# A change to a kernel

A Trainium2 kernel in raw Bass. Each change is traced through the code before it is run; then its result is given, and at the end why.

## The inputs

From the reference program:

~~~python
D_MODEL = 1024
BATCH = 1
SEQ = 256
DEPTH = 2
GRID_W = 64
CTX_LEN = 256
HEAD_DIM = 64
MIX_WIDTH = D_MODEL
A_HEADS = MIX_WIDTH // (2 * HEAD_DIM)
A_WIDTH = A_HEADS * HEAD_DIM
DECAY_LORA = 64
ICLR_LORA = 64
GATE_LORA = 128
B_HEADS = MIX_WIDTH // (2 * HEAD_DIM)
B_KV_HEADS = 2
WINDOW = 128
BLOCK = 128
C_HEADS = MIX_WIDTH // (2 * HEAD_DIM)
NA_KH = 8
NA_KW = 16
NA_QC = 16
NA_KC = 32
D_HEADS = MIX_WIDTH // (2 * HEAD_DIM)
D_KV_HEADS = 2
D_FF = 4 * D_MODEL
ROPE_BASE = 10000.0
NORM_EPS = 1e-6
GN_EPS = 64e-5
NEG_INF = -1e30
ATTN_SCALE = HEAD_DIM ** -0.5
N_EVEN = (DEPTH + 1) // 2
N_ODD = DEPTH // 2
A_IN = 3 * A_WIDTH + 2 * DECAY_LORA + 2 * ICLR_LORA + GATE_LORA
B_IN = (B_HEADS + 2 * B_KV_HEADS) * HEAD_DIM
C_IN = 3 * C_HEADS * HEAD_DIM
D_IN = (D_HEADS + 2 * D_KV_HEADS) * HEAD_DIM
EVEN_IN = A_IN + B_IN
ODD_IN = C_IN + D_IN
DEPTH_2 = 1
NSA_HEADS = 8
NSA_KV_GROUPS = 2
NSA_GROUP = NSA_HEADS // NSA_KV_GROUPS
NSA_HEAD_DIM = 64
ROPE_THETA = 500000.0
def setup_inputs(seed=0):
    out = dict(first_inputs(seed))
    for name, value in second_inputs(seed + 1).items():
        if name != "x":
            out[name + "_2"] = value
    return out
def setup_inputs(seed=0):
    import zlib
    import numpy as np
    out = dict(_drawn_inputs(seed))
    spreads = {}
    factors = {'a_w2': 8.0,
     'a_a0': 4.377,
     'a_gn_w': 3.195,
     'a_gn_b': 6.48,
     'b_sink': 8.0,
     'd_q_gain': 8.0,
     'd_k_gain': 8.0,
     'norm_mix_w_2': 4.207,
     'cmp_pe_k_2': 64.0,
     'cmp_pe_v_2': 64.0,
     'ret_gn_w_2': 8.0,
     'norm_ffn_w_2': 13.117,
     'ffn_conv_b_2': 26.881,
     'norm_final_w_2': 7.788,
     'c_rpb': 3.006}
    for name, (base, spread) in spreads.items():
        noise = np.random.default_rng([zlib.crc32(name.encode()), seed]).standard_normal(out[name].shape)
        drawn = base * np.exp(spread * noise) if base else spread * noise
        out[name] = jnp.asarray(drawn.astype(out[name].dtype))
    for name, factor in factors.items():
        out[name] = (out[name] * factor).astype(out[name].dtype)
    return out
~~~

## The kernel

This version passes the check below. Parts that the changes do not touch are left out, as marked.

~~~python
def program(nc, I, C, out):
    import math
    import concourse.bass as bass
    from concourse import mybir
    from contextlib import ExitStack
    F32, F32R = mybir.dt.float32, mybir.dt.float32r
    ALU = mybir.AluOpType
    ACT = mybir.ActivationFunctionType
    AX = mybir.AxisListType
    MUL, ADD, SUB, MAX = ALU.mult, ALU.add, ALU.subtract, ALU.max
    ctx = ExitStack()
    AREA = 53200
    WIN = []
# ... lines 14 to 21 stand in the diff
            self.of, self.value = None, 0
    class Count:
        def __init__(self, name):
            self.h, self.n = ctx.enter_context(nc.semaphore(name)), 0
        def tick(self, *points, by=1):
            self.n += by
            for p in points:
                p.of, p.value = self, self.n
            return self.h, by
        def now(self):
            p = Point()
            p.of, p.value = self, self.n
            return p
    class Stub:
        def then_inc(self, sem, by):
            return self
        def matmul(self, *a, **k):
            return self
        def wait_ge(self, sem, value):
            return self
        transpose = activation = tensor_tensor = tensor_scalar = scalar_tensor_tensor = tensor_copy = matmul
        reciprocal = tensor_reduce = memset = dma_start = tensor_tensor_scan = matmul
    class Line:
        def __init__(self, name):
            self.done = Count(name)
            self.e, self.seen = None, {}
        def begin(self, e):
            self.e, self.seen, self.done.n = e, {}, 0
        def tick(self, *points):
            return self.done.tick(*points)
        def last(self):
            return self.done.now()
        def mark(self, point):
            point.of, point.value = self.done, self.done.n
        def wait_ge(self, *points):
            if isinstance(self.e, Stub):
                return
            far = {}
            for p in points:
                if p is not None and p.value > max(self.seen.get(p.of, 0), far.get(p.of, 0)):
                    far[p.of] = p.value
                assert p is None or p.of is not None
            for c, v in far.items():
                self.e.wait_ge(c.h, v)
                self.seen[c] = v
    pe, ve, sc, gp, sp = Line("tensor_done"), Line("vector_done"), Line("scalar_done"), Line("pool_done"), Line("sync_done")
    ENG = [pe, ve, sc, gp]
    table = {}
    def at(*key):
        return table.setdefault(key, Point())
    loads = []
    def landing(name):
        c = Count("landed_" + name)
        loads.append(c)
        return c
    def stage(name):
        return [at("stage", name, q) for q in ENG]
    top = [0]
    def sb(*shape):
        n = 1
        for x in shape:
            n *= x
        a = arena[:, top[0]:top[0] + n]
        top[0] += n
        assert top[0] <= AREA, top[0]
        if len(shape) == 2:
            a = a.rearrange("p (a b) -> p a b", a=shape[0])
        elif len(shape) == 3:
            a = a.rearrange("p (a b c) -> p a b c", a=shape[0], b=shape[1])
        return a
    def sb_within(n):
        if top[0] // 2048 != (top[0] + n - 1) // 2048:
            top[0] = (top[0] + 2047) // 2048 * 2048
        return sb(n)
    def sb_aligned(*shape):
# ... lines 97 to 111 stand in the diff
    xt_at = top[0]
    XT, XH = sb(8, 512), sb(8, 512)
    X = Pair(XH, XT)
    NSLOT = 4
    RING = [sb(2048) for _ in range(NSLOT)]
    ring_top = top[0]
    HIGH = [sb(2048) for _ in range(3)]
    RING += HIGH
    high_top = top[0]
    h_at = top[0]
    H = sb(4, 1024)
    gb_at = top[0]
    GB = sb(2, 1024)
    VC = sb(512)
    MOD = [sb(48, 2), sb(48, 2)]
    DER = sb(8, 8, 2)
    SSQ = sb(4, 2)
    RS = sb(4, 4)
    DIAG = extra[:, 2048:2560].rearrange("p (a b) -> p a b", a=4)
    SV = sb(8, 32)
    arow = [sb(256), sb(256)]
    sel = sb(2)
    tiny = sb(64)
    eps, eps_gn, spare_root = [tiny[:, i:i + 1] for i in (63, 62, 61)]
    ident = sb(128)
    bones = sb(128)
    JUNK = extra[:, 2560:3584]
    plan = []
    def step(*a):
        plan.append(a)
    class Use:
        def __init__(self, b, before):
            self.b, self.before, self.full, self.empty = b, before, Point(), Point()
    idle = [(b, None) for b in banks]
    uses = {}
    def take(*key):
        assert idle, "no bank"
        b, before = idle.pop(0)
        assert key not in uses, key
        uses[key] = Use(b, before)
    def give(*key):
        u = uses[key]
        idle.append((u.b, u.empty))
    def bank(*key):
        return uses[key]
# ... lines 157 to 166 stand in the diff
            self.slot = live[ring_at[0] % len(live)]
            ring_at[0] += 1
            self.ap = RING[self.slot]
            self.parts = parts(self.ap)
# ... lines 171 to 178 stand in the diff
    def chunk(key, parts, n, nk, whole=False):
        w = chunks[key] = Chunk(key, parts, n, nk, whole)
        v = w.ap[:, 0:n].rearrange("p (k f) -> p k f", k=nk)
        step("load", key)
        if whole:
            w.v, w.ready = v, w.landed
        else:
            w.v = Pair(w.high.rearrange("p (k f) -> p k f", k=nk), v)
            if early[0] is None:
                step("split", key)
            else:
                plan.insert(early[0], ("split", key))
        here()
    def here():
        early[0] = len(plan)
    def cols(key, W, c0, n, k0=0, nk=8, whole=False):
        src = W[k0 * 128:(k0 + nk) * 128, c0:c0 + n].rearrange("(k p) f -> p k f", p=128)
        chunk(key, lambda r: [(r[:, 0:nk * n].rearrange("p (k f) -> p k f", k=nk), src)], nk * n, nk, whole)
    def cols_of(key, W, pieces, nk=8):
        tot = sum(n for _, n in pieces)
        def parts(r):
            v = r[:, 0:nk * tot].rearrange("p (k f) -> p k f", k=nk)
            col, res = 0, []
            for c0, n in pieces:
                res.append((v[:, :, col:col + n], W[0:nk * 128, c0:c0 + n].rearrange("(k p) f -> p k f", p=128)))
                col += n
            return res
        chunk(key, parts, nk * tot, nk)
    def run(*gens):
        gens, over = list(gens), object()
        while gens:
            for g in list(gens):
                if next(g, over) is over:
                    gens.remove(g)
    def advance(gens):
        over = object()
        return [g for g in gens[::-1] if next(g, over) is not over][::-1]
    def staggered_(gens):
        going, gens = [], list(gens)
        while gens or going:
            if gens:
                going.append(gens.pop(0))
            going = advance(going)
            yield
    def staggered(gens):
        run(staggered_(gens))
    def slowed(g):
        for x in g:
            yield
            yield
    def by(n, g):
        for i, x in enumerate(g):
            if i % n == n - 1:
                yield x
    mark = top[0]
    VR = [sb(128) for _ in range(4)]
    place, row, pairs = {}, 0, []
    def vec(name, ap):
        nonlocal row
        n = ap.shape[0]
        place[name] = (row, n)
        done_ = 0
        while done_ < n:
            m = min(n - done_, 128 - row % 128)
            pairs.append((VR[row // 128][row % 128:row % 128 + m, :], ap[done_:done_ + m, :]))
            row += m
            done_ += m
    def rows(ap):
        return ap.rearrange("(n q) -> n q", q=128)
    def both(g):
        r, n = row, I[g].shape[1] // 128
# ... lines 250 to 256 left out
    assert row == 128
# ... lines 258 to 273 left out
    for g in ("d_q_gain", "d_k_gain"):
        place[g] = (row, 1)
        for a in range(2):
            pairs.append((VR[row // 128][row % 128:row % 128 + 1, a * 64:a * 64 + 64], I[g]))
        row += 1
    assert row <= 512
    pairs.append((bones, C["bones"]))
# ... lines 281 to 285 left out
    def mod(i, s):
        cols(("mod", i, s), I["w_ada"][i], s * 256, 256, whole=True)
        take("mod", i, s)
        order_of_mod.append((i, s))
# ... lines 290 to 308 left out
    def normed(T, k, before=None):
# ... lines 310 to 337 left out
        d = 4 + 2 * i + (part == 5)
        for s in range(streams):
            spreads["gate", i, part, s] = (lambda k, s=s: DER[:, d, k, s:s + 1], GB[:, s, :], [at("gate", i, part), *ends])
            yield from spread_(("gate", i, part, s))
    outs = {}
    class Out:
        def __init__(self, parts, x, ntok, O, points, ready, add, gate, then):
            self.parts, self.x, self.ntok, self.O, self.points, self.ready = parts, x, ntok, O, points, ready
            self.add, self.gate, self.then = add, gate, then
    trailing = []
    def fours(W, k0, nk, x0=0):
        return [(W, k0 + k, x0 + k, min(4, nk - k)) for k in range(0, nk, 4)]
    def out_proj(name, parts, x, ntok, O, points=(), ready=None, add=False, gate=False, then=()):
        outs[name] = Out(parts, x, ntok, O, points, ready, add, gate, then)
        for c in range(2):
            if c and (then or not gate):
                step("root table")
            for m in range(ntok):
                take("out", name, c, m)
            for y, (W, k0, x0, nk) in enumerate(parts):
                cols(("out", name, c, y), W, c * 512, 512, k0, nk)
                if c == 0 or y < len(parts) - 2:
                    step("out", name, c, y, tuple(range(ntok)))
                elif y == len(parts) - 1:
                    for m in range(ntok):
                        step("out", name, c, y - 1, (m,))
                        if then and m > 1:
                            next(then[m - 2])
                        step("out", name, c, y, (m,))
                        if then and m > 1:
                            next(then[m - 2])
                            next(then[m - 2])
                        step("out block", name, c, m)
                        give("out", name, c, m)
                        if then:
                            last = then[m - 1] if m == ntok - 1 else iter(())
                            next(last, None)
                            for _ in range(3):
                                next(then[m])
                                next(last, None)
            if c == 0:
                for m in range(ntok):
                    step("out block", name, c, m)
                    give("out", name, c, m)
        trailing[:] = then[-1:]
        if ntok == 2:
            trail()
    def trail(n=3):
        for _ in range(n):
            for g in trailing:
                next(g, None)
    at_x = lambda i: (lambda f, s: DER[:, i, f, s:s + 1], lambda f, s: MOD[i][:, f, s:s + 1])
    ff_x = lambda i, d: (lambda f, s: DER[:, d, f, s:s + 1], lambda f, s: MOD[i][:, 24 + f, s:s + 1])
    gain_of = {}
    def gains(i, g, part, d):
        gain_of[d] = (i, g, part)
        step("gain", d)
    step("first columns")
    take("vc", 0)
    step("vc 0")
    give("vc", 0)
    step("silu")
    step("root table")
    norms["m0"] = Norm(*at_x(0), None, [at("h", 0)], [at("gain", 0)])
    tiles = [normed("m0", k) for k in range(4)]
    step("load h", 0)
    for n, _ in enumerate(modulation(0, 0, 8)):
        step("more columns", n)
        if n == 5:
            for g in tiles * 3:
                next(g)
# ... lines 409 to 415 stand in the diff
    top[0] = mark
    gains(0, "g_pre_mix", 1, 0)
    staggered(tiles)
    xr = x_ready("m0", range(4))
    m_layer = top[0]
    OT_e = sb_aligned(8, 512)
    m_out = top[0]
    pA = sb(15, 512)
    m_b = top[0]
    qB = sb(4, 512)
    kB = sb(2, 512)
    vB = sb(4, 128)
    PT0 = GB[:, 0, 0:512]
    Rx_e, cosx_e, sinx_e = sb(128), sb(256), sb(256)
    wmask = sb_within(512).rearrange("p (a b) -> p a b", a=2)
    identb = sb_within(128)
    snk = sb(8)
    mu0 = sb(15)
    step("even start")
    W_e = I["w_in_even"][0]
    even_x = xr
    for j in range(4):
        if j % 2 == 0:
            cols(("qB", j // 2), W_e, 1920 + j * 128, 256)
        if j == 0:
            take("qB", 0)
            take("qB", 1)
            step("qB first")
        if j > 1:
            take("qB", j)
        step("qB", j)
        give("qB", j)
    cols(("kB",), W_e, 2432, 128)
    take("kB")
    step("kB")
    give("kB")
    cols(("vB",), W_e, 2560, 128)
    take("vB", 0)
    step("vB", 0)
    give("vB", 0)
    take("vB", 1)
    step("vB", 1)
    give("vB", 1)
    one = sb(128)
    snkb = sb(8)
    take("sink")
    step("sink")
    give("sink")
    step("round masks")
    rot_tmp = sb(256)
    sets = {}
    HALVES = [(0, 64), (64, 128)]
    class Attention:
        def __init__(self, items, points, more):
            self.items, self.points = items, points
            gb = GB.rearrange("p a b -> p (a b)")
            tiles = [gb[:, i * 512:i * 512 + 512] for i in range(4)] + [more[:, i * 512:i * 512 + 512] for i in range(4)]
            self.NP, self.NT, self.lag = 4, 3, 3
            self.P = [tiles[2 * i:2 * i + 2] for i in range(4)]
            self.PT = [[extra[:, i * 512:i * 512 + 512] for i in (2 * j, 2 * j + 1)] for j in range(3)]
            self.st = sb(4, 16)
        def stat(self, i, which, n):
            return self.st[:, i % 4, 4 * which:4 * which + n]
    def attend(S, ready=lambda i: True):
        a = sets[S]
        items, lag, open_ = a.items, a.lag, None
        for i in range(len(items) + lag + 1):
            if 0 <= i - lag < len(items):
                for h in range(2):
                    take("turned", S, i - lag, h)
                step("turn p", S, i - lag)
# ... lines 487 to 542 left out
    for pair in range(4):
        g = pair // 2
        for t, n in ((0, 512), (256, 256)):
            for qt in range(2):
                c = t + qt * 128
                items.append(dict(
# ... lines 549 to 577 left out
    for _ in range(LANES):
# ... lines 579 to 583 left out
        lanes.append(z)
    wide = [extra[:, i * 1024:i * 1024 + 1024] for i in range(3)]
# ... lines 586 to 595 left out
    Zb = extra[:, 3072:3328].rearrange("p (a b c) -> p a b c", a=2, b=2)
    ka1 = spare_or_new(4)
    PNs = [sb(2, 8) for _ in range(4)]
    step("recurrence start")
# ... lines 600 to 650 left out
    def lane(n, queue):
        for _ in range(4 * n):
            yield
        while queue:
            u = queue.pop(0)
# ... lines 656 to 683 left out
            step("prep decay", p, d)
            yield
            step("prep exps", p, d)
            yield
            step("prep scale", p, d)
            yield
            step("prep last", p, d)
            prepared.add((p, d))
            yield
        step("prep rk", p)
        yield
        take("bonus", p)
        step("prep bonus", p)
        give("bonus", p)
    def preparing(first):
        yield from first
        for p in range(1, 4):
            while p > 1 and not all((p - 2, d, h) in finished for d in range(2) for h in range(2)):
                yield
            yield from prepare(p)
    def chain(p):
        for i in range(1, 8):
            while not all((p, d, order[d][i] // NCH) in finished for d in range(2)):
                yield
            if i < 7:
                take("z", p, i)
            take("zy", p, i)
            step("chain", p, i)
            if i < 7:
                give("z", p, i)
            give("zy", p, i)
            yield
        chained.add(p)
        take("mean", p)
        step("gn mean", p)
        give("mean", p)
        yield
        step("gn squares", p)
        yield
        take("var", p)
        step("gn var", p)
        give("var", p)
        yield
        for i in range(4):
            step("gn recip", p, i)
            if i % 2:
                yield
        take("gate", p)
        step("gn out", p)
        give("gate", p)
    def units_of(p):
        return [at("unit free", p, d, h) for d in range(2) for h in range(2)]
    pending = []
    now = prepare(0)
    while (0, 0) not in prepared:
        next(now)
    left = iter([(0, i) for i in range(16, 24)] + [(1, i) for i in range(24)])
    def conditions():
        for i, f in left:
            mod(i, f)
            yield
            turn_row(i, f)
            yield
    work = [(p, d, h) for p in range(4) for h in (1, 0) for d in range(2)]
    def chaining():
        for p in range(3):
            yield from chain(p)
    run(*[lane(n, work) for n in range(LANES)], preparing(now), chaining(), conditions())
    step("end", "units")
    pending = [chain(3)]
    step("gate", 0, 2)
# ... lines 755 to 761 stand in the diff
    def others():
        for k in FIRST[:7]:
            step("part o", k)
            yield
    assert all(a.offset % AREA >= high_top and not gb_at <= a.offset % AREA < gb_at + 2048 for a in [g2s, *[x for y in (ET, FF, RT) for b in y for x in b]])
    run(*pending, others(), slowed(gate_rows_(0, 2, 2, stage("units"))))
    step("part o last")
    step("end", "recurrence")
# ... lines 770 to 775 stand in the diff
             then=[normed("f0", k, True) for k in range(4)])
    xr = x_ready("f0", range(4))
    step("end", "mix0")
    top[0] = m_layer
    gains(1, "g_pre_mix", 1, 2)
    ffs = {}
    def ffn(i, ntok, xr, T, norm_gain, norm_shift, points):
        n = ntok * 128
        nt = 8192 // n
        F = ffs[i] = Buffers()
        F.n, F.nt, F.xr, F.start = n, nt, xr, points
        F.h1 = Pair(sb_aligned(nt, n), sb_aligned(nt, n))
        F.O = sb(ntok, 1024)
        step("gate", i, 5)
        for part in range(32 // nt):
            if part:
                step("end", ("ff1 read", i))
            later = []
            for j in range(nt):
                first = n == 512 and part == 0 and j < 4
                if j % 2 == 0 and not (first and j):
                    for y in (0, 1) if first else (j // 2,):
                        cols(("ff1", i, part, y), I["w_ff1"][i], (part * nt + 2 * y) * 128, 256)
                if first and j == 0:
                    for f in range(4):
                        take("ff1", i, 0, f)
                    step("ff1 half", i, 0, (0, 1, 2))
                    trail(1)
                    step("ff1 half", i, 0, (3,))
                    trail()
                    step("ff1 half", i, 1, (0, 1, 2, 3))
                if not first:
                    take("ff1", i, part, j)
                step("ff1", i, part, j)
                give("ff1", i, part, j)
                later.append(j)
                if len(later) > 2:
                    step("ff1 part", i, part, later.pop(0))
                if part == 0 and j == 3:
                    run(gate_rows_(i, 5, ntok // 2, []))
            for j in later:
                step("ff1 part", i, part, j)
            step("end", ("ff1", i, part))
            parts = fours(I["w_ff2"][i], part * nt, nt)
            end = part == 32 // nt - 1
            if end:
                norms[T] = Norm(norm_gain, norm_shift, ("ff2", i, part), [*stage(("ff1", i, part))])
            out_proj(("ff2", i, part), parts, F.h1, ntok, F.O, (), {j: [at("ff1 part", i, part, j)] for j in range(nt)},
                     part > 0, end, then=[normed(T, k, True) for k in range(ntok)] if end else ())
        return x_ready(T, range(ntok))
    xr = ffn(0, 4, xr, "m1", lambda f, s: DER[:, 2, f, s:s + 1], lambda f, s: MOD[1][:, f, s:s + 1], [*stage("mix0")])
    norms["m1"].made = [at("gain", 2)]
    step("end", "ff0")
    top[0] = m_layer
    OT_o = sb_aligned(8, 256)
    m_c = top[0]
    Rx_o, cosx_o, sinx_o, cmask, flipm = sb(128), sb(256), sb(256), sb(256), sb(128)
    bias = sb(2, 8, 256)
    rp = I["c_rpb"]
    bias_pairs = []
    for qt in range(2):
        for rq in range(2):
            for h in range(8):
                src = bass.AP(tensor=rp.tensor, offset=rp.offset + (h * 15 + 7 - (2 * qt + rq)) * 31 + 15 - 63,
                              ap=[[1, 64], [31, 4], [1, 64]])
# ... lines 841 to 847 stand in the diff
        if j % 2 == 0:
            cols(("qD", j // 2), W_o, 1536 + j * 128, 256)
        take("qD", j)
        step("qD", j)
        give("qD", j)
        if j > 1:
            trail(2 * j - 3)
    cols(("kD",), W_o, 2048, 128)
    take("kD")
    step("kD")
    give("kD")
    cols(("vD",), W_o, 2176, 128)
    take("vD", 0)
    step("vD", 0)
    give("vD", 0)
# ... lines 863 to 868 stand in the diff
        for k in range(4):
            take("vC", k)
        for y in range(2):
            cols(("vC", y), W_o, 1024, 512, y * 4, 4)
            for k in range(4):
                step("vC", y, k)
                if y:
                    give("vC", k)
                step("load bias", next(bias_loads))
                yield
        for j in range(4):
            if j % 2 == 0:
                cols(("qC", j // 2), W_o, j * 128, 256)
            take("qC", j)
            step("qC", j)
            give("qC", j)
            yield
        for j in range(4):
            if j % 2 == 0:
                cols(("kC", j // 2), W_o, 512 + j * 128, 256)
            take("kC", j)
            step("kC", j)
            give("kC", j)
            yield
        c_done.append(True)
    step("mask bias")
    TMP, SQ = [sb(512) for _ in range(3)], [sb(512) for _ in range(3)]
    qg = sb(1)
    step("q gain")
    d_parts = [(("kD",), kD[:, 0, :], 512, col("d_k_gain"))] + [(("qD", j), qD[:, j, :], 256, qg) for j in range(4)]
    def d_rotate(n_):
        for x in range(n_, 5, 3):
            take("d sums", x)
            step("d sums", x)
            yield
            give("d sums", x)
            step("d var", x)
            yield
            step("d recip", x)
            yield
            step("d norm", x)
            yield
            name, a, n, g = d_parts[x]
            rotate(name, a[:, 0:256], 256, Rx_o, cosx_o, sinx_o, TMP[n_][:, 0:256], [at("odd consts"), at("d norm", x)])
            yield
            if x == 0:
                swap("kD", kD[:, 0, :], kD[:, 1, :], [at("rotated", ("kD",))])
            d_turned.append(name)
            yield
    items, d_turned = [], []
    for kind in "DC":
        for pair in range(4):
            g = pair // 2
            for qt in range(2):
                s = slice(qt * 128, qt * 128 + 128)
                if kind == "C":
                    it = dict(q=qC[:, pair, s], k=[kC[h0:h1, pair, :] for h0, h1 in HALVES], points=[at("bias masked"), at("qC", pair), at("kC", pair), at("vC")],
                              masks=[(h, flipm, bias[:, qt, 2 * pair + h, :], lambda b: b[:, 0, 0:256]) for h in range(2)],
                              kts=[(k * 128, 128, [vC[:, k, (2 * pair + h) * 64:(2 * pair + h) * 64 + 64] for h in range(2)]) for k in range(4)])
                else:
                    it = dict(q=qD[:, pair, s], k=halves(kD, g), points=[at("rotated", ("qD", pair))], masks=[],
                              kts=[(k * 128, 128, [vD[:, k, g * 64:g * 64 + 64]] * 2) for k in range(4)])
                items.append(dict(ns=1, n=512, oc=qt * 128, begin=True, end=True, open=qt == 0,
                                  close=OT_o[:, (0 if kind == "C" else 4) + pair, :] if qt else None, **it))
    more_p = sb(2048)
    sets["DC"] = Attention(items, [*stage("ff0"), at("swapped", "kD"), at("vD")], more_p)
    def d_then_c():
        while len(d_turned) < 5:
            yield
        yield from attend("DC", lambda i: i < 8 or c_done)
    run(c_proj(), d_rotate(0), d_rotate(1), d_rotate(2), d_then_c())
# ... lines 940 to 945 stand in the diff
        step("part o odd", k)
    O_o = sb(2, 1024)
    gains(1, "g_pre_ff", 4, 3)
    step("end", "odd parts")
    norms["f1"] = Norm(*ff_x(1, 3), "mix1", [*stage("odd parts")], [at("gain", 3)])
    out_proj("mix1", fours(I["w_out"][1], 0, 8), OP_o, 2, O_o, (), {k: [at("part o odd", k // 2 * 2)] for k in range(8)}, gate=True,
             then=[normed("f1", k, True) for k in range(2)])
    xr = x_ready("f1", range(2))
    step("end", "mix1")
    top[0] = m_layer
    xr = ffn(1, 2, xr, "m2", lambda f, s: col("norm_mix_w_2", f), None, [*stage("mix1")])
    step("end", "ff1")
    top[0] = m_layer
    W_2 = I["w_in_2"][0]
    oN, oNh = sb_aligned(4, 256), sb(4, 256)
    ga = sb(2, 2048)
    qr, kr, vr, gr = sb(4, 256), sb(4, 256), sb(2, 1024), sb(2, 1024)
    Rr, cosr, sinr, tmpr = sb(128), sb(256), sb(256), sb(256)
    m_n = top[0]
    Rn, cosn, sinn, cm, c01 = sb(128), sb(256), sb(256), sb(2, 16), sb(2, 16)
# ... lines 966 to 972 stand in the diff
            cols(("qN", j // 2), W_2, j * 128, 256)
        take("qN", j)
        step("qN", j)
        give("qN", j)
    cols(("kcv",), W_2, 512, 256)
    cols_of(("ksw",), W_2, [(768, 128), (1024, 128)])
    for nm in ("kcv", "ksw"):
        for g in range(2):
# ... lines 981 to 986 stand in the diff
        take("vsw", k)
        step("vsw", k)
        give("vsw", k)
    gt = sb(2, 24)
    cols(("gt",), W_2, 1280, 128)
    take("gt", 0)
    step("gt", 0)
    give("gt", 0)
    take("gt", 1)
    step("gt", 1)
    give("gt", 1)
    step("round caus")
    tmpn = sb(256)
    blk = sb(16, 2, 15)
    hid, hidT = sb(256), sb(2, 30)
    kcT, vcm = sb(30), sb(2, 64)
    CMP = {"kc": ("cmp_pe_k_2", "cmp_w1_k_2"), "vc": ("cmp_pe_v_2", "cmp_w1_v_2")}
    def n_prepare():
        t = [at("caus rounded"), at("gt")]
        swap("kcv", KCV[:, 0].rearrange("p a b -> p (a b)"), KCV[:, 1].rearrange("p a b -> p (a b)"), [at("kv", "kcv", g) for g in range(2)])
        for i in range(2):
            rotate(("ksw", i), KSW[:, 0, i, :], 256, Rn, cosn, sinn, tmpn, [*t, at("kv", "ksw", i)])
            yield
        swap("ksw", KSW[:, 0].rearrange("p a b -> p (a b)"), KSW[:, 1].rearrange("p a b -> p (a b)"), [at("rotated", ("ksw", i)) for i in range(2)])
        for j in range(4):
            rotate(("qN", j), qN[:, j, :], 256, Rn, cosn, sinn, tmpn, t)
            yield
        for nm in ("kc", "vc"):
            step("blocks", nm)
            take("hid", nm)
            for half in range(2):
                cols((nm, "w1", half), I[CMP[nm][1]][0], 0, 256, half * 8, 8, whole=True)
                step("compress", nm, half)
                yield
            step("gelu", nm)
            give("hid", nm)
            yield
            take("hid turned", nm)
            step("turn hid", nm)
            give("hid turned", nm)
            yield
            take("cmp", nm)
            step("compressed", nm)
            give("cmp", nm)
        yield from attend("N")
    items = []
    for pair in range(4):
        g = pair // 2
        for qt in range(2):
            q, n = qN[:, pair, qt * 128:qt * 128 + 128], 128 * (qt + 1)
            gates = gt[:, qt, 6 * pair:6 * pair + 6].rearrange("p (h b) -> p h b", b=3)
            items.append(dict(
                ns=1, n=15, q=q, k=[kcT[h0:h1, g * 15:g * 15 + 15] for h0, h1 in HALVES], points=[at("rotated", ("qN", pair)), at("compressed", "kc")],
                masks=[(h, ident, cm[:, qt, 0:15], lambda b: b[:, 0, 0:15]) for h in range(2)], m01=c01[:, qt, 0:15],
                gates=gates[:, :, 0:1], oc=qt * 128, begin=True, end=False, open=qt == 0, close=None,
                kts=[(0, 15, [vcm[0:15, g, :]] * 2)]))
            items.append(dict(
                ns=2, n=n, q=q, k=halves(KSW[:, :, :, 0:n], g), points=[at("swapped", "ksw")],
                masks=[(h, rr(identn), rr(caus).unsqueeze(1).to_broadcast([128, 2, 128]), lambda b, n=n: b[:, :, n - 128:n]) for h in range(2)],
                gates=gates[:, :, 1:3], oc=qt * 128, begin=False, end=True, open=False, close=oN[:, pair, :] if qt else None,
                kts=[(s * n + k * 128, 128, [vsw[:, k, s * 128 + g * 64:s * 128 + g * 64 + 64]] * 2) for s in range(2) for k in range(qt + 1)]))
    more_p = sb(2048)
    sets["N"] = Attention(items, [at("compressed", "vc")], more_p)
    def r_proj():
        for nm, c0 in (("qr", 1304), ("kr", 1816)):
            for j in range(4):
                if j % 2 == 0:
                    cols((nm, j // 2), W_2, c0 + j * 128, 256)
                take(nm, j)
                step("qkr", nm, j)
                give(nm, j)
                yield
        turns = iter([("qr", j) for j in range(4)] + [("kr", j) for j in range(4)])
        for nm, c0, n in (("vr", 2328, 2), ("gr", 3352, 2), ("ga", 4376, 4)):
            for j in range(n):
                for k in range(2):
                    take(nm, j, k)
                for y in range(2):
                    cols((nm, j, y), W_2, c0 + j * 512, 512, y * 4, 4)
                    for k in range(2):
                        step("vg", nm, j, y, k)
                        if y:
                            give(nm, j, k)
                        yield
# ... lines 1071 to 1078 stand in the diff
    ST = [sb(384) for _ in range(4)]
    oR = sb(2, 1024)
    a0, a1, a2 = tiny[:, 0:8], tiny[:, 8:16], tiny[:, 16:24]
    step("merge start")
    def branch(name, Wb, nk):
        for c in range(2):
            for m in range(2):
                take("branch", name, c, m)
            for y in range(nk // 4):
                cols(("branch", name, c, y), Wb, c * 512, 512, y * 4, 4)
                for m in range(2):
                    step("branch", name, c, y, m, nk)
                    if y == nk // 4 - 1:
                        give("branch", name, c, m)
                    yield
    def retention(h):
        take("ret s", h)
        step("ret s", h)
        give("ret s", h)
        yield
        for i in range(2):
            take("ret o", h, i)
            step("ret o", h, i)
            give("ret o", h, i)
            yield
            step("ret square", h, i)
        yield
    spreads["ret",] = (lambda k: col("ret_gn_w_2", k), gwr, stage("second attention"))
    run(spread_(("ret",)))
    step("ret gates")
    run(branch("nsa", I["w_nsa_branch_2"][0], 4), staggered_(retention(h) for h in range(4)))
    step("ret norm")
    oT = Pair(*[XH[:, i:i + 4, :].rearrange("p a (b c) -> p (a b) c", b=2) for i in (0, 4)])
    for i in range(2):
        step("ret gated", i)
        for q in (0, 4):
            take("ret turned", i, q)
            step("ret turn", i, q)
            give("ret turned", i, q)
    zT = Pair(*[XT[:, i:i + 4, :].rearrange("p a (b c) -> p (a b) c", b=2) for i in (0, 4)])
    def z_turn(c):
        take("z turned", c)
        step("z turn", c)
        give("z turned", c)
    for n, _ in enumerate(branch("ret", I["w_ret_branch_2"][0], 8)):
        if n in (5, 6):
            z_turn(n - 5)
    for c in range(2):
        for m in range(2):
            take("mix2", c, m)
    for y in range(2):
        if y:
            z_turn(2)
            z_turn(3)
        for c in range(2):
            cols(("mix2", c, y), I["w_mix_out_2"][0], c * 512, 512, y * 4, 4)
            for m in range(2):
                step("mix2", c, y, m)
                if y:
                    give("mix2", c, m)
    step("end", "merge")
    top[0] = m_layer
    norms["u"] = Norm(lambda f, s: col("norm_ffn_w_2", f), None, None, [*stage("merge")])
    staggered(normed("u", k) for k in range(2))
    up_x = x_ready("u", range(2))
    aT = Pair(sb_aligned(24, 256), sb(24, 256))
    U = [sb(256) for _ in range(4)]
    later = []
    W_u = I["w_ffn_up_2"][0]
    for j in range(44):
        if j % 2 == 0:
# ... lines 1150 to 1153 left out
        later.append(j)
        if len(later) > 2:
            step("gated", later.pop(0))
# ... lines 1157 to 1198 left out
    def tensor(e):
# ... lines 1200 to 1425 left out
        def prep_lora(p, d):
            s, w, a = slice(64 * d, 64 * d + 64), bank("w", p, d), bank("a", p, d)
            pe.wait_ge(w.before, at("recurrence consts"), at("pA gates"))
# ... lines 1429 to 1514 left out
        def compressed(nm):
            u = bank("cmp", nm)
            pe.wait_ge(u.before, at("hidT", nm), at("second consts"))
# ... lines 1518 to 1530 left out
        def ret_s(h):
            u = bank("ret s", h)
            pe.wait_ge(u.before, *stage("second attention"))
# ... lines 1534 to 1581 left out
    def vector(e):
# ... lines 1583 to 1764 left out
        def unit_grams(p, d, half):
            z, b = lane_of[p, d, half][0], bank("gram l", p, d, half)
            ve.wait_ge(ve.last(), at("l", p, d, half), at("recurrence consts"))
# ... lines 1768 to 1933 left out
        def part_o_odd(k):
            lo, hi = [a[:, k:k + 2, :] for a in (OP_o.lo, OP_o.hi)]
            ve.wait_ge(ve.last(), at("o odd rounded", k))
            e.tensor_tensor(rr(lo), lo, rr(hi, F32), SUB).then_inc(*ve.tick(at("part o odd", k)))
# ... lines 1938 to 1951 left out
        def round_caus():
            ve.wait_ge(ve.last(), at("second consts"))
# ... lines 1954 to 2061 left out
        steps = {"vc 0": lambda: vc(0), "vc 1": lambda: vc(1), "turn": turn, "split": split, "gain": gain, "gate": gate,
                 "spread": spread, "diag": diag, "x": norm_x, "x lo": x_lo, "residual": residual, "out block": out_block,
                 "even start": even_start, "qB": qB_, "vB": vB_, "sink": sink, "pA": pA_, "rotate": rotate_, "swap": swap_,
                 "round masks": round_masks, "round caus": round_caus, "scores": scores, "scale p": scale_p, "values": values, "recurrence start": recurrence_start,
# ... lines 2066 to 2071 left out
                 "part o odd": part_o_odd, "qN": qN_, "kv": kv_, "vsw": vsw_, "blocks": blocks, "turn hid": turn_hid,
# ... lines 2073 to 2079 left out
    def scalar(e):
# ... lines 2081 to 2084 left out
        def load_h(n):
            c = landed_h
            sc.wait_ge(*(stage("recurrence") if n else ()))
# ... lines 2088 to 2104 left out
        def split(key):
            w = chunks[key]
            sc.wait_ge(sc.last(), w.landed, *w.high_free)
# ... lines 2108 to 2252 left out
        def part_o_last():
            sc.wait_ge(sc.last(), at("gn out", 3), *stage("units"))
# ... lines 2255 to 2263 left out
        def odd_start():
            sc.wait_ge(*stage("ff0"))
            load(landed_odd, at("odd consts"), [(Rx_o, C["Rax"]), (cosx_o, C["cosax"]), (sinx_o, C["sinax"]), (cmask, C["cmask"]),
# ... lines 2267 to 2294 left out
        def part_o_odd(k):
            lo, hi = [a[:, k:k + 2, :] for a in (OP_o.lo, OP_o.hi)]
            sc.wait_ge(sc.last(), *stage("odd attention"))
            copy(rr(hi), lo).then_inc(*sc.tick(at("o odd rounded", k)))
        def second_start():
# ... lines 2300 to 2302 left out
            load(landed_second, at("second consts"), [
# ... lines 2304 to 2332 left out
        def merge_start():
            sc.wait_ge(sc.last(), *stage("second attention"))
# ... lines 2335 to 2340 left out
        def ret_o(h, i):
            u, c = bank("ret o", h, i), 4 * i + h
            sc.wait_ge(sc.last(), u.full, *stage("second attention"))
# ... lines 2344 to 2378 left out
        steps = {"load h": load_h, "more columns": more_columns, "silu": silu, "mod": mod, "split": split, "spread": spread,
# ... lines 2380 to 2385 left out
                 "part o last": part_o_last, "ff1": ff1, "ff1 part": ff1_part, "odd start": odd_start, "qD": qD_, "kD": kD_, "vD": vD_,
                 "kC": kC_, "d sums": d_sums, "d var": d_var, "part o odd": part_o_odd, "second start": second_start,
# ... lines 2388 to 2395 left out
    def gpsimd(e):
        gp.begin(e)
        def unit_grams(*u):
            z, before = lane_of[u]
            (p, d, half), free = u, [at("unit free", *before)] if before else stage("even")
            gp.wait_ge(gp.last(), at("recurrence consts"), *free)
# ... lines 2402 to 2415 left out
        def part_o(k):
            gp.wait_ge(gp.last(), *stage("units"), *([at("gn out", k)] if k < 4 else []))
# ... lines 2418 to 2425 left out
        def mask_bias():
            for qt in range(2):
                gp.wait_ge(gp.last(), at("odd consts"), at("bias"))
# ... lines 2429 to 2446 left out
    landed_first, landed_columns, landed_h, landed_even, landed_units, landed_odd, landed_bias, landed_ret, landed_second, landed_decay, stored = [
        landing(x) for x in ("first", "columns", "h", "even", "units", "odd", "bias", "ret", "second", "decay", "stores")]
    def sync(e):
# ... lines 2450 to 2460 left out
        def recurrence_start():
            sp.wait_ge(*stage("even"))
            load(landed_units, at("recurrence consts"),
# ... lines 2464 to 2473 left out
        steps = {"first columns": first_columns, "load": ring, "recurrence start": recurrence_start, "load bias": load_bias,
# ... lines 2475 to 2482 left out
    block = ctx.enter_context(nc.Block())
# ... lines 2484 to 2579 left out
~~~

## The check

Each version is built for the chip and then run in the instruction-level simulator with its race detector on. The run must end, and the outputs must be finite and agree with the reference within bounds. A version can fail by a data race, a semaphore race, a deadlock, NaN or inf, wrong values, a read of memory that it has not written, or a refusal by the build. The simulator fills memory that was never written with NaN and refuses most reads of bytes that still belong to an earlier tile.

## Change 1, to the kernel above

~~~diff
--- before.py
+++ after.py
@@ -14,8 +14,11 @@
     with ExitStack() as under:
         for i in range(AREA // 2048):
             WIN.append(under.enter_context(nc.sbuf_tensor(f"window{i}", [128, 2048], F32R)))
+        under.enter_context(nc.sbuf_tensor("beyond", [128, AREA - len(WIN) * 2048], F32R))
+        over_extra = under.enter_context(nc.sbuf_tensor("window_extra", [128, 2048], F32R))
     arena = ctx.enter_context(nc.sbuf_tensor("arena", [128, AREA], F32))
     extra = ctx.enter_context(nc.sbuf_tensor("extra", [128, 3584], F32))
+    extra_name = extra[:, :].tensor.name
     banks = [ctx.enter_context(nc.psum_tensor(f"bank{i}", [128, 512], F32)) for i in range(8)]
     class Point:
         def __init__(self):
@@ -97,15 +100,17 @@
         top[0] = (top[0] + 2047) // 2048 * 2048
         return sb(*shape)
     def rr(a, dt=None):
-        c = a.offset % AREA
+        of_extra = a.tensor.name == extra_name
+        size = 3584 if of_extra else AREA
+        c = a.offset % size
         span = sum((n - 1) * step for step, n in list(a.ap)[1:])
-        assert c // 2048 == (c + span) // 2048 < len(WIN), (c, span)
-        w = WIN[c // 2048][:, :]
+        assert c // 2048 == (c + span) // 2048 < (1 if of_extra else len(WIN)), (c, span)
+        w = (over_extra if of_extra else WIN[c // 2048])[:, :]
         if dt is not None:
             w = w.bitcast(dt)
         ap = [list(x) for x in a.ap]
         ap[0][0] = w.ap[0][0]
-        return bass.AP(tensor=w.tensor, offset=(a.offset // AREA) * 2048 + c % 2048, ap=ap)
+        return bass.AP(tensor=w.tensor, offset=(a.offset // size) * 2048 + c % 2048, ap=ap)
     class Pair:
         def __init__(self, hi, lo):
             self.hi, self.lo = hi, lo
@@ -157,10 +162,17 @@
     landed_ring = [Count(f"landed_ring{i}") for i in range(len(RING))]
     loads += landed_ring
     live = list(range(len(RING)))
-    ring_at, high_at = [0], [0]
-    ring_free, high_free = [()] * len(RING), [()] * 3
+    ring_at = [0]
+    HIGH.append(extra[:, 0:2048])
+    ring_free, high_free = [()] * len(RING), [()] * 4
+    turns = [0, 1, 2]
     early = [None]
     chunks = {}
+    def lend(name):
+        high_free[3] = tuple(stage(name))
+        turns.insert(1, 3)
+    def back():
+        turns.remove(3)
     class Chunk:
         def __init__(self, key, parts, n, nk, whole):
             self.key, self.n, self.nk, self.whole = key, n, nk, whole
@@ -171,8 +183,8 @@
             self.free, self.landed, self.used = ring_free[self.slot], Point(), Point()
             ring_free[self.slot] = (self.used,)
             if not whole:
-                i = high_at[0] % 3
-                high_at[0] += 1
+                i = turns.pop(0)
+                turns.append(i)
                 self.high, self.high_free = HIGH[i][:, 0:n], high_free[i]
                 high_free[i] = (self.used,)
                 self.rounded, self.ready = Point(), Point()
@@ -409,7 +421,7 @@
     n_more = (len(more_pairs) + 5) // 6
     assert n_more <= 7
     del live[NSLOT:]
-    high_free[:] = ring_free[NSLOT:]
+    high_free[0:3] = ring_free[NSLOT:]
     take("vc", 1)
     step("vc 1")
     give("vc", 1)
@@ -755,7 +767,7 @@
     gate_of = {(0, 2): "g_post_mix", (0, 5): "g_post_ff", (1, 2): "g_post_mix", (1, 5): "g_post_ff"}
     live.extend((2, 3))
     ring_free[2:NSLOT] = [tuple(stage("units"))] * 2
-    high_free[:] = [tuple(stage("units"))] * 3
+    high_free[0:3] = [tuple(stage("units"))] * 3
     here()
     OP = Pair(XH, OT_e)
     FIRST = [4, 5, 6, 7, 0, 1, 2, 3]
@@ -770,6 +782,7 @@
     step("load h", 1)
     top[0] = m_out
     O_e = sb(4, 1024)
+    lend("recurrence")
     gains(0, "g_pre_ff", 4, 1)
     norms["f0"] = Norm(*ff_x(0, 1), "mix0", [at("h", 1), *stage("recurrence")], [at("gain", 1)])
     out_proj("mix0", [(I["w_out"][0], k, k, 4) for k in (4, 0)], OP, 4, O_e, (), {k: [at("part o", k)] for k in range(8)}, gate=True,
@@ -841,7 +854,6 @@
                 bias_pairs.append((bias[rq * 64:rq * 64 + 64, qt, h, :].rearrange("p (a b) -> p a b", a=4), src))
     qC, kC, vC = sb(4, 256), sb(4, 512), sb(4, 512)
     qD, kD, vD = sb(4, 256), sb(2, 512), sb(4, 128)
-    step("odd start")
     W_o = I["w_in_odd"][0]
     odd_x = xr
     for j in range(4):
@@ -863,6 +875,8 @@
     take("vD", 1)
     step("vD", 1)
     give("vD", 1)
+    step("odd start")
+    back()
     c_done = []
     bias_loads = iter(range(0, len(bias_pairs), 4))
     def c_proj():
@@ -940,6 +954,7 @@
     step("end", "odd attention")
     top[0] = m_c
     OP_o = Pair(sb_aligned(8, 256), OT_o)
+    lend("odd attention")
     step("gate", 1, 2)
     run(gate_rows_(1, 2, 1, stage("odd attention")))
     for k in range(0, 8, 2):
@@ -966,7 +981,6 @@
     caus, identn = sb_within(128), sb_within(128)
     w2k, w2v = sb(2, 128), sb(2, 64)
     qN, KCV, KSW = sb(4, 256), sb(2, 2, 256), sb(2, 2, 256)
-    step("second start")
     second_x = xr
     for j in range(4):
         if j % 2 == 0:
@@ -981,6 +995,7 @@
             take("kv", nm, g)
             step("kv", nm, g)
             give("kv", nm, g)
+    step("second start")
     vsw = sb(2, 256)
     cols_of(("vsw",), W_2, [(896, 128), (1152, 128)])
     for k in range(2):
@@ -1071,8 +1086,10 @@
                     for which, i in [x for _, x in zip(range(1), turns)]:
                         x = (qr if which == "qr" else kr)[:, i, :]
                         rotate((which, i), x, 256, Rr, cosr, sinr, tmpr, [at("ret consts"), at("qkr", "kr", 3)])
+    back()
     run(n_prepare(), r_proj())
     step("end", "second attention")
+    lend("second attention")
     top[0] = m_n
     Z = sb(2, 1024)
     dec, gwr = sb(4, 384), sb(1024)
~~~

### Trace

1. The hunks, in order.
 - (a) Under the temporary stack, `beyond` and `over_extra` are added after the `WIN` tensors, and `extra_name` is taken.
 - (b) `rr` chooses between the arena windows and `over_extra`.
 - (c) `HIGH` gains `extra[:, 0:2048]`, `high_free` has four entries, `turns` replaces `high_at`, and `lend`/`back` appear.
 - (d) `Chunk` takes its high buffer from `turns`.
 - (e) Two resets now write `high_free[0:3]`.
 - (f) `lend("recurrence")` comes before mix0.
 - (g) "odd start" moves from before qD to after vD, followed by `back()`.
 - (h) `lend("odd attention")` is added.
 - (i) "second start" moves after the kv steps.
 - (j) `back()` comes before `run(n_prepare(), r_proj())`, and `lend("second attention")` after it.

2. Does `over_extra` lie on `extra`? There are 53200 // 2048 = 25 windows, which is 25 × 8192 = 204800 bytes per partition. `beyond` has 53200 − 51200 = 2000 columns, or 8000 bytes, ending at 212800. `arena` also takes 53200 × 4 = 212800 bytes, so `extra` and `window_extra` both start there. 212800 is 64 × 3325, so 32- or 64-byte rounding adds nothing. The temporary total is 212800 + 8192 = 220992. The permanent total stays 212800 + 14336 = 227136, below 224 KiB = 229376, and the change does not enlarge it. The overlay therefore matches.

3. Is `rr` right for the new buffer? For an AP of `extra`, size is 3584, and the slice 0:n with n ≤ 2048 has c + span ≤ 2047, hence window 0 < 1. The new offset is partition × 2048 + c, matching a 2048-wide row. Arena APs still divide by 53200. Could an old call on `extra` now hit the assert? Such a call before the change would have been mapped into an arena window and touched other bytes, so a passing kernel cannot have depended on one.

4. Who writes and reads `HIGH[3]`? The scalar `split` waits on `w.landed, *w.high_free`. The printed `part o odd` shows the hi/lo pattern going through `rr`; the bodies of the two `split` steps are largely left out. The consuming PE step waits for readiness, so `used` comes after the vector subtraction too. The buffer's columns 0:n are made before any read, as for the other three.

5. Run the rotation. `turns` is [0,1,2], rotated somehow, say [a,b,c]. After `insert(1, 3)` it is [a,3,b,c]. The first chunk takes a, the second 3, then b, c, a, 3. Each index has its own `high_free[i] = (self.used,)`, so reuse waits on the proper chunk. `turns.remove(3)` finds exactly one 3 at each `back()`, since every `back` follows a `lend`. The iterator called `turns` in `r_proj` is local to that function; `Chunk.__init__` still sees the outer list.

6. Can an early split wait on a stage that lies behind it? `plan.insert(early[0], ("split", key))` puts a split at the position left by the preceding chunk. For mix0's first chunk that is the `here()` before "part o", which is ahead of `step("end", "recurrence")`. If it used buffer 3, scalar would wait for its own later stage and hang. The insertion at index 1 matters here: the first chunk takes a, waiting only on stage("units"). The second chunk's split goes after the first chunk's load, which is appended behind the stage end. The same holds for mix1 (first chunk after "odd attention") and for the first nsa branch chunk. Whole chunks take no turn.

7. Is anything else in `extra[:, 0:2048]` alive during a loan? `DIAG` is 2048:2560 and `JUNK` 2560:3584, both clear. `wide` covers 0:3072 in the recurrence, and `high_free[3]` waits for all four engines at stage("recurrence"). Attention `PT` covers 0:3072; loans two and three wait for the end of the odd and second attention. The third loan is never returned, and no printed later user of these columns exists.

8. On return, can `PT` be written while HIGH[3] is read? In "DC", the last possible readers are the qD, kD and vD matmuls. A `PT` tile is filled from a "turned" bank after "turn p" on PE. The Trainium skill's TensorE page states that MATMULs start and complete in program order, so a wait on the PE count of "turn p" covers the earlier vD reads. The vector read in `split` precedes those matmuls through readiness. For "N" the same chain covers vsw and gt, because `back()` stands ahead of every `r_proj` chunk.

9. Moving "odd start" takes `sc.wait_ge(*stage("ff0"))` away from ahead of scalar's qD, kD and vD copies. Do these writes still wait for ff0? From the aligned base, 2048 + 1024 + 4096 + 5120 = 12288, so qD, kD and vD occupy 12288..16384. ffn 0's `F.h1` has hi at 0..8192 and lo at 8192..16384; `F.O` starts at 16384. The tiles qD, kD and vD thus lie in h1.lo, whose last readers are the ff2 matmuls. The qD evacuation follows its own PE matmul, later in PE order than all ff2 work. The bank dependence therefore replaces the lost wait. The printed readers of "odd consts" (`mask_bias`, `rotate`) come later in the plan. The bodies of `qD_`, `kD_` and `vD_` are left out.

10. "second start" on scalar loads constants; qN is a vector step, and kv and vsw are steps of both vector and scalar. Printed waits on "second consts" are in `compressed` and `round_caus`, both planned after its new place. No semaphore changes its number of increments, and counts are regenerated.

11. One more question on `HIGH`: it now has four members when the recurrence carves scratch. `RING += HIGH` copied three before the append, so `RING` stays at seven. Any loop over `HIGH` in the omitted recurrence lines cannot be judged here.

12. No printed line leads to a failure. The riskiest new access is the scalar split into `HIGH[3]` of mix0's second chunk, over the recurrence's `wide`; `high_free[3] = tuple(stage(name))` with `turns.insert(1, 3)` closes both race and hang. Residual risk sits in unseen evacuation waits and unseen uses of `HIGH`. The forecast is a pass.

Verdict before the run: it passes the check (chance of passing: 79 in 100).

### Result

The version passed the check. It also gave the right result on a Trainium2 chip.

## Why change 1 passed

A near version deadlocked:

~~~text
DeadlockException: Deadlock detected!
simulate(): machine quiescent with 41 timeline(s) still parked — deadlock:
  Core 0: ACT waits for an instruction of its own.
  Core 0: ACT is stuck at I-1937 (EventSemaphore, just before kernel.py:2101): scala
~~~

From that version to this one:

~~~diff
--- before.py
+++ after.py
@@ -171,5 +171,5 @@
     def lend(name):
         high_free[3] = tuple(stage(name))
-        turns.insert(0, 3)
+        turns.insert(1, 3)
     def back():
         turns.remove(3)
~~~

The fragile point is where a split lands in the plan. `chunk` runs `plan.insert(early[0], ("split", key))`, which puts a split at the spot left by the last `here()`. For the first mix0 chunk that is the `here()` ahead of the "part o" steps, so its split stands before `step("end", "recurrence")`. `lend` sets `high_free[3] = tuple(stage(name))`, which includes scalar's own point, and the scalar `split` waits on `*w.high_free`. Whichever chunk takes buffer 3 must therefore have its split behind that stage end.

`turns.insert(1, 3)` ensures this. The first chunk takes an older buffer, guarded by `stage("units")`. Its load is appended after the stage end and `here()` follows, so the second chunk's split, in buffer 3, lands behind it.

With `turns.insert(0, 3)` the first chunk took buffer 3, and the run stopped with "ACT waits for an instruction of its own" at an EventSemaphore on ACT, I-1937. The message does not name the split; the first mix0 one is likely. The rule comes from the code's insertion and wait lines: a scalar wait placed ahead of the scalar instruction that satisfies it never clears.

The trace in hindsight. The forecast was right. Step 6 decided it: it named the hang that would follow if the first mix0 chunk used buffer 3, and closed it with the insertion at index 1; the near run shows a self-wait on ACT when that index is 0. One figure in step 9 is false: `qD`, `kD` and `vD` take 1024 + 1024 + 512 columns, so they occupy 12288..14848 and not 12288..16384. They still lie inside h1.lo, so the step's conclusion stands.

Steps 9 and 10 rested partly on left-out bodies (`qD_`, `kD_`, `vD_`, `second_start`), and step 10 did not check which earlier buffers the bytes of `qN` overlay. Step 11 left open the omitted recurrence lines that may loop over `HIGH`. The passing check found no fault in any of these, nor in the overlay of step 2; the chip's right result is separate evidence for this version.

To carry over. When a buffer is lent behind a stage and its fill is inserted at an earlier plan position, find the position of the first fill that takes it: if the filling engine's own stage point lies later, the engine waits for itself.
